# A change to a kernel

A Trainium2 kernel in raw Bass. Each change is traced through the code before it is run; then its result is given, and at the end why.

## The inputs

From the reference program:

~~~python
D_MODEL = 1024
BATCH = 1
SEQ = 128
DEPTH = 1
DEC_BATCH = 1
DEC_SEQ = 256
PAST_LEN = 128
GRID_W = 64
D_MIX = D_MODEL
D_RNN = D_MIX // 2
D_FOURIER = D_MIX - D_RNN
RNN_HEADS = 8
RNN_HEAD_DIM = D_RNN // RNN_HEADS
CONV_W = 4
CONV_LEFT = 2
RG_C = 8.0
FOURIER_GROUPS = 4
FOURIER_GROUP_DIM = D_FOURIER // FOURIER_GROUPS
D_IN = 2 * D_RNN + D_FOURIER
N_GROUPS = 4
EXPERTS_PER_GROUP = 4
N_EXPERTS = N_GROUPS * EXPERTS_PER_GROUP
TOP_K = 2
D_EXPERT = D_MODEL // 2
ALPHA = (2.0 * DEPTH) ** 0.25
BETA = (8.0 * DEPTH) ** -0.25
LN_EPS = 1e-5
N_MOD = 6
kernel_name = "hybrid_rglru_fnet_hmoe_flow_step"
~~~

The reference program's inputs, by name, type and shape:

~~~text
x_prompt: float32 [1, 128, 1024]
x_sample: float32 [1, 256, 1024]
state_rglru: float32 [1, 1, 2, 512]
c: float32 [1, 1024]
c_ctx: float32 [1024]
ln_in_g: float32 [1024]
ln_in_b: float32 [1024]
w_ada: float32 [1, 1024, 6144]
b_ada: float32 [1, 6144]
w_in: float32 [1, 1024, 1536]
conv_w: float32 [1, 4, 512]
conv_b: float32 [1, 512]
rg_wa: float32 [1, 2, 8, 64, 64]
rg_ba: float32 [1, 2, 512]
rg_wi: float32 [1, 2, 8, 64, 64]
rg_bi: float32 [1, 2, 512]
rg_lam: float32 [1, 2, 512]
fn_w: float32 [1, 4, 128, 128]
fn_b: float32 [1, 512]
w_out: float32 [1, 1024, 1024]
ln1_g: float32 [1, 1024]
ln1_b: float32 [1, 1024]
router_g_w: float32 [1, 1024, 4]
router_g_b: float32 [1, 4]
router_e_w: float32 [1, 1024, 16]
router_e_b: float32 [1, 16]
ex_w_gate: float32 [1, 16, 1024, 512]
ex_w_up: float32 [1, 16, 1024, 512]
ex_w_down: float32 [1, 16, 512, 1024]
ln2_g: float32 [1, 1024]
ln2_b: float32 [1, 1024]
~~~

## The kernel

This version passes the check below. Parts that the changes do not touch are left out, as marked.

~~~python
from contextlib import ExitStack
import numpy as np
import concourse.bass as bass
from concourse import mybir
F32 = mybir.dt.float32
F32R = mybir.dt.float32r
BF16 = mybir.dt.bfloat16
I32 = mybir.dt.int32
ALU = mybir.AluOpType
ACT = mybir.ActivationFunctionType
AX = mybir.AxisListType
P = 128
D = 1024
# ... lines 14 to 17 left out
NT = TOK // P
# ... lines 19 to 21 left out
NE = 16
# ... lines 23 to 27 left out
ALPHA = 2.0 ** 0.25
# ... lines 29 to 39 left out
CAP = P
PASSES = TOK // CAP
NSLOT = 2 * TOK
HS = NSLOT // 2
XCOL = NSLOT + CAP
NU = 3 * NE
LAST = NE - 1
# ... lines 47 to 59 left out
B_BA, B_BI, B_LAM, B_ST, B_FB, NB = 0, 8, 16, 24, 32, 36
SH1, SC1, G1, SH2, SC2, G2 = range(6)
def constants():
# ... lines 63 to 68 left out
    for pb in range(PASSES):
        c[:, C_ROW + 1 + pb] = np.arange(P) + pb * CAP
# ... lines 71 to 92 left out
def build(nc, t):
    ctx = ExitStack()
    with ctx:
# ... lines 96 to 103 left out
        xn = at("xn", o, [P, NT, D])
# ... lines 105 to 123 left out
        stat = keep("stat", [P, NT, 16])
# ... lines 125 to 149 left out
        assert end <= base + nc.sbuf_bytes_remaining
# ... lines 151 to 155 left out
        assert 12288 + KD // 2 * XCOL * 4 <= 26624 and KD // 2 * XCOL * 4 <= 16384
        xs = [at("xs0", A0 + 26624, [P, KD, CAP]), at("xs1", A0 + 30720, [P, KD, CAP])]
        sg = at("sg", A0 + 34816, [P, FE])
        hid = at("hid", A0 + 36864, [P, FE])
        hTs = at("hTs", A0 + 38912, [P, KF, CAP])
        selT = [at("selT0", A0 + 40960, [P, TOK], F32R), at("selT1", A0 + 70016, [P, TOK], F32R)]
        y12 = at("y12", A0 + 43008, [P, NT, D])
# ... lines 163 to 168 left out
        g2r = at("g2r", rows0 + 4 * D * 4, [P, 2, D])
        ln2 = at("ln2", rows0 + 6 * D * 4, [P, 2, D])
        hT = at("hT", B0, [P, KD, W])
        mixT = at("mixT", B0 + 6272, [P, CR, TOK])
        FTs = at("FTs", B0 + KD * W * 4, [P, 2, TOK])
        rtmp = at("rtmp", B0 + KD * W * 4, [P, 2, W])
        assert KD * W * 4 + 2 * W * 4 <= RB and 6272 + CR * TOK * 4 <= KD * W * 4 and B0 + RB == rows0
        o = B0 + RB
        gr = at("gr", o, [P, CR, W]); o += CR * W * 4
        xf = at("xf", o, [P, FG, W]); o += FG * W * 4
        Z = at("Z", o, [P, 2, NT, 2 * P]); o += 2 * NT * 2 * P * 4
        dft = at("dft", o, [P, NDFT]); o += NDFT * 4
        fnw = at("fnw", o, [P, FG, P]); o += FG * P * 4
        hfb = at("hfb", o, [P, 2, W]); o += 2 * W * 4
        assert o <= end
        rows = at("rows", rows0, [P, 8, D])
        o = A0
        gtmp = at("gtmp", o, [P, 3, 4, W])
        pos = at("pos", o, [P, 2, D])
        o += max(3 * 4 * W * 4, 2 * D * 4)
        xc = at("xc", o, [P, CR, W]); o += CR * W * 4
        xpad = at("xpad", o, [P, CR, XW + 1]); o += CR * (XW + 1) * 4
        lnin = at("lnin", o, [P, 2, D])
        wbd = at("wbd", o, [P, 16, P]); o += 16 * P * 4
        assert o <= B0, (o, B0)
        yfs = at("yfs", A0, [P, CR, TOK])
        rowA = at("rowA", B0 + 2 * RB, [P, P])
        rowB = at("rowB", B0 + 2 * RB + P * 4, [P, P])
        PS = ctx.enter_context(nc.psum_tensor("PS", [P, 8, 512], F32))
        s = {n: sem(n) for n in (
            "const_in iota_in rowA_in rowB_in lnin_in wbd_in smallw_in ln1_in ln2_in rtr_in cols_ps "
            "cols_sb cond_done zeroed ln_xhat xT_ps xT_sb mrow_sb modT_ps mod_sb h_done win_ps win_sb "
            "conv_done gate_ps gate_act rec_v mult_done q_done ta_done sq_done scan_done gelu_t gelu_th "
            "gelu_done yr_done z_ps z_sb f_ps f_sb yf_ps yf_sb row_ps row_sb mix_ps x1n "
            "x1_done h2_done mod2_done h2hi h2lo h2T_ps h2T_sb lg_ps assign_done rank_ps route_done "
            "pos_pool p1_used state_done st_ps st_row st_out tri_done dve_step act_step pool_step "
            "pw_done selA_done sel_done prow_ps prow_sb disp_ps disp_sb tail0 io_done comb_done "
# ... lines 206 to 212 stand in the diff
        ring_in = [sem(f"ring_in{k}") for k in range(SLOTS)]
        def unit3(buf, n=512):
            return buf[:, :].rearrange("p (k n) -> p k n", n=n)
        def need(eng, name, value):
            if isinstance(value, int) and value <= 0:
                return
            eng.wait_ge(s[name], value)
        def p1_loaded(eng, u):
            slot = (u + 1) % RING
            eng.wait_ge(ring_in[slot], 16 * ((u + 1) // RING + (slot > 0)))
        block = ctx.enter_context(nc.Block())
        ada = t["w_ada"][0].rearrange("(k p) n -> p k n", p=P)
        win = t["w_in"][0].rearrange("(k p) n -> p k n", p=P)
        wout = t["w_out"][0].rearrange("(k p) n -> p k n", p=P)
        p1_units = ([(ada, SH1 * D), (ada, SC1 * D), (win, 0), (ada, SH1 * D + 512), (ada, SC1 * D + 512)]
                    + [(win, 1024), (win, 512)]
                    + [(ada, G1 * D), (ada, G1 * D + 512), (ada, SH2 * D), (ada, SH2 * D + 512),
                       (ada, SC2 * D), (ada, SC2 * D + 512)]
                    + [(wout, 0), (wout, 512)] + [(ada, G2 * D), (ada, G2 * D + 512)])
        WIN_UNIT = [2, 5, 6]
        used_before = {RING: 1, RING + 1: 2, RING + 2: 5, RING + 3: 5}
        GATE_WITHIN = {5: 1, 6: 3, 7: 4, 8: 6}
        GATE_AFTER = {4: 0, 5: 2, 7: 5, 8: 7}
        ADA = [(SH1, 0), (SC1, 0), (SH1, 1), (SC1, 1), (G1, 0), (G1, 1), (SH2, 0), (SH2, 1), (SC2, 0), (SC2, 1),
               (G2, 0), (G2, 1)]
        ADA_GROUPS = [2, 4, 6, 10, 12]
        ADA_UNIT = [0, 1, 3, 4, 7, 8, 9, 10, 11, 12, 15, 16]
        ADA_COUNT = [1, 2, 3, 4, 8, 9, 10, 11, 12, 13, 16, 17]
        ABANK = [6, 6, 4, 6] + [6, 4] * 3 + [6, 6]
        experts = [
            t["ex_w_gate"][0].rearrange("e (k p) n -> p e k n", p=P),
            t["ex_w_up"][0].rearrange("e (k p) n -> p e k n", p=P),
            t["ex_w_down"][0].rearrange("e (k p) n -> p e k n", p=P),
        ]
        ring_base = [sum(1 for u in range(NP1) if (u + 1) % RING == k) if k < RING else 0 for k in range(SLOTS)]
        def unit(e, j):
            if j < 2:
                return j if e == 0 else 3 * e - 1 + j
            return min(3 * e + 4, NU - 1)
        order = sorted((unit(e, j), e, j) for e in range(NE) for j in range(3))
        def loaded(eng, v):
            eng.wait_ge(ring_in[v % SLOTS], 16 * (ring_base[v % SLOTS] + v // SLOTS + 1))
        def weights(v, n=512):
            return unit3(ring[v % SLOTS], n)
        def used(eng, v):
            need(eng, "unit_used", v + 1)
        def tokens_of(eng, e):
            return eng.value_load(cnt[0:1, 1 + e:2 + e], min_val=0, max_val=TOK)
        def fork(eng, n, few, many):
            with eng.If(n > HALF):
                many()
            with eng.Else():
                few()
        def most_of(eng):
            return eng.value_load(cnt[0:1, 0:1], min_val=0, max_val=TOK)
        def overflow(eng, most, body):
            with eng.If(most > CAP):
                with eng.Fori(1, PASSES) as pb:
                    with eng.If(most > pb * CAP):
                        with eng.Fori(0, NE) as e:
# ... lines 273 to 279 stand in the diff
        def y_parts(e):
            return (yh2, yl2) if e == LAST else (yh, yl)
        @block.sync
        def _(sp):
            for i in range(NT):
                tokens = t["x_prompt"][0] if i == 0 else t["x_sample"][0, (i - 1) * P:i * P]
                sp.dma_start(xn[:, i, :], tokens).then_inc(x_in[i], 16)
                if i > 0:
                    sp.dma_start(pos[:, i - 1, :], t["pos"][(i - 1) * P:i * P]).then_inc(pos_in[i - 1], 16)
            for u, (src, c0) in enumerate(p1_units):
                if u >= RING:
                    sp.wait_ge(s["p1_used"], used_before.get(u, u + 1 - RING))
                sp.dma_start(unit3(ring[(u + 1) % RING]), src[:, :, c0:c0 + 512]).then_inc(ring_in[(u + 1) % RING], 16)
                if u == 6:
                    sp.wait_ge(s["zeroed"], 1)
                    for gi, n in enumerate(("rg_wa", "rg_wi")):
                        for h in range(2):
                            sp.dma_start(wbd[64 * h:64 * h + 64, 8 * gi:8 * gi + 8, 64 * h:64 * h + 64],
                                         t[n][0].rearrange("d (c q) i j -> q i (d c) j", q=2)[h]).then_inc(s["wbd_in"], 16)
                    sp.dma_start(fnw[:, :, :], t["fn_w"][0].rearrange("g i j -> i g j")).then_inc(s["smallw_in"], 16)
                    sp.dma_start(dft[:, :], t["dft"]).then_inc(s["smallw_in"], 16)
                if u == 12:
                    sp.dma_start(cst[:, C_IOTA:], t["const"][:, C_IOTA:]).then_inc(s["iota_in"], 16)
            for v, e, j in order:
                if v < RING:
                    sp.wait_ge(s["p1_used"], NP1 + 1 - RING + v)
                elif v < SLOTS:
                    sp.wait_ge(s["x1_done"], NT)
                else:
                    sp.wait_ge(s["unit_used"], v - SLOTS + 1)
                sp.dma_start(weights(v, D if j == 2 else 512), experts[j][:, e]).then_inc(ring_in[v % SLOTS], 16)
            sp.wait_ge(s["unit_used"], NU - SLOTS + 1)
            for r, n in enumerate(("ln2_g", "ln2_b")):
                sp.dma_start(ln2[:, r, :], t[n].partition_broadcast(P)).then_inc(s["ln2_in"], 16)
            sp.wait_ge(s["route_done"], 1)
            most = most_of(sp)
            def again(k, pb, e):
                sp.wait_ge(s["ov_acc"], k * NT + 1)
                for j in range(3):
                    sp.dma_start(unit3(ring[j], D if j == 2 else 512),
                                 experts[j][:, bass.ds(e, 1)].rearrange("p a k n -> p (a k) n")).then_inc(s["ov_in"], 16)
            overflow(sp, most, again)
            for i in range(NT):
                sp.wait_ge(s["fin_done"], i + 1)
                dst = t["y_prompt"][0] if i == 0 else t["y_sample"][0, (i - 1) * P:i * P]
                sp.dma_start(dst, y12[:, i, :]).then_inc(s["out_done"], 16)
            sp.wait_ge(s["out_done"], 16 * NT)
        @block.scalar
        def _(act):
            n_step = [0]
            def root(n):
                i = n % NT
                act.wait_ge(s["var_done"], n + 1)
                act.activation(stat[:, i, 13:14], stat[:, i, 13:14], ACT.Sqrt).then_inc(s["root_done"], 1)
            def link(ins):
                n_step[0] += 1
                ins.then_inc(s["act_step"], 1)
                act.wait_ge(s["act_step"], n_step[0])
            act.dma_start(rowA[0:NA, :], t["colsA"]).then_inc(s["rowA_in"], 16)
            act.dma_start(cst[:, 0:C_IOTA], t["const"][:, 0:C_IOTA]).then_inc(s["const_in"], 16)
            act.dma_start(rowB[0:NB, :], t["colsB"]).then_inc(s["rowB_in"], 16)
            act.wait_ge(s["cols_sb"], 1)
            for q, c0 in enumerate((A_CTX, A_C)):
                act.activation(cond[:, :, q], cols[:, c0:c0 + KD], ACT.Exp, scale=-1.0).then_inc(s["cond_done"], 1)
            act.activation(spl[:, 0, :], cols[:, NA + B_LAM:NA + B_LAM + 8], ACT.Abs).then_inc(s["act_step"], 1)
            n_step[0] += 1
            act.wait_ge(s["act_step"], n_step[0])
            act.activation(spl[:, 1, :], spl[:, 0, :], ACT.Exp, scale=-1.0).then_inc(s["cond_done"], 1)
            def ada_rows(n):
                act.wait_ge(s["p1_used"], ADA_COUNT[n])
                need(act, "modT_ps", n)
                act.copy(mrow[:, :], PS[:, ABANK[n], :]).then_inc(s["mrow_sb"], 1)
            def x_cols(i):
                if i == 0:
                    act.wait_ge(s["zeroed"], 3)
                for hf in range(2):
                    act.wait_ge(s["xT_ps"], 2 * i + hf + 1)
                    act.copy(hT[:, 4 * hf:4 * hf + 4, TC[i]:TC[i] + P],
                             PS[:, 2 * i + hf, :].rearrange("p (k n) -> p k n", n=P)).then_inc(s["xT_sb"], 1)
            root(0)
            x_cols(0)
            root(1)
            x_cols(1)
# ... lines 363 to 393 left out
            for w in range(12):
# ... lines 395 to 404 left out
                elif w < 8:
# ... lines 406 to 470 left out
            def x_in(e):
# ... lines 472 to 483 left out
                def many():
                    act.copy(dst[:, 0:KD // 2, :], xTa[:, :, bass.ds(off, CAP)])
                    act.copy(dst[:, KD // 2:, :], xTb[:, :, bass.ds(off, CAP)]).then_inc(s["xs_ready"], 1)
# ... lines 487 to 503 left out
            def y_out(e):
                used(act, unit(e, 2))
                if e < LAST:
# ... lines 507 to 517 left out
            def g2_copy(n):
                if n == 0:
                    used(act, unit(NE - 2, 0))
                act.wait_ge(s["g2_ps"], n + 1)
                act.copy(g2r[:, n // 2, (n % 2) * 512:(n % 2 + 1) * 512], PS[:, 7, :]).then_inc(s["g2_sb"], 1)
# ... lines 523 to 537 left out
            most = most_of(act)
            def again(k, pb, e):
                off = act.value_load(cnt[0:1, bass.ds(pb * NE + e + 1 + NE, 1)], min_val=0, max_val=NSLOT)
                act.wait_ge(s["ov_acc"], k * NT + 1)
                act.copy(xs[0][:, 0:KD // 2, :], xTa[:, :, bass.ds(off, CAP)])
                act.copy(xs[0][:, KD // 2:, :], xTb[:, :, bass.ds(off, CAP)]).then_inc(s["ov_xs"], 1)
# ... lines 544 to 549 left out
            overflow(act, most, again)
# ... lines 551 to 553 left out
        def _(dve):
            n_step = [0]
            n_norm = [0]
            def step(ins):
                n_step[0] += 1
                ins.then_inc(s["dve_step"], 1)
            def link(ins):
                step(ins)
                dve.wait_ge(s["dve_step"], n_step[0])
            def norm_var(x, st):
                step(dve.bn_stats(st[:, 0:6], x[:, 0:512]))
                link(dve.bn_stats(st[:, 6:12], x[:, 512:1024]))
                link(dve.bn_aggr(st[:, 12:14], st[:, 0:12].rearrange("p (a b) -> p a b", b=6)))
                dve.tensor_scalar(st[:, 13:14], st[:, 13:14], LN_EPS, None, ALU.add).then_inc(s["var_done"], 1)
            def norm_root(st):
                n_norm[0] += 1
                dve.wait_ge(s["root_done"], n_norm[0])
                link(dve.reciprocal(st[:, 13:14], st[:, 13:14]))
            def norm_stats(x, st):
                norm_var(x, st)
                norm_root(st)
# ... lines 575 to 585 left out
            for i in range(NT):
                dve.wait_ge(x_in[i], 16)
                if i > 0:
                    dve.wait_ge(pos_in[i - 1], 16)
                    link(dve.tensor_tensor(xn[:, i, :], xn[:, i, :], pos[:, i - 1, :], ALU.add))
                norm_stats(xn[:, i, :], stat[:, i, :])
                dve.tensor_scalar(xn[:, i, :], xn[:, i, :], stat[:, i, 12:13], stat[:, i, 13:14],
                                  ALU.subtract, ALU.mult).then_inc(s["ln_xhat"], 1)
# ... lines 594 to 615 left out
            def modulate(hf):
# ... lines 617 to 629 left out
                for k in range(k0, k0 + 4):
                    for q, (c0, n) in enumerate(SEG):
                        last = dve.tensor_scalar(hT[:, k, c0:c0 + n], hT[:, k, c0:c0 + n], cmod[:, 0, k, q:q + 1],
                                                 cmod[:, 1, k, q:q + 1], ALU.mult, ALU.add)
                    last.then_inc(s["h_done"], 1)
# ... lines 635 to 638 left out
            for c in range(CR):
                dve.wait_ge(s["win_sb"], c + 1)
                for k in range(4):
# ... lines 642 to 645 left out
                    elif k < 3:
# ... lines 647 to 651 left out
            for b in range(2):
# ... lines 653 to 662 left out
                for it in range(4 * b, 4 * b + 4):
                    c, d = it // 2, it % 2
                    for n, (c0, m) in enumerate(SEG):
                        st = cols[:, NA + B_ST + 4 * d + c:NA + B_ST + 4 * d + c + 1] if n else 0.0
# ... lines 667 to 669 left out
                        sc_ = dve.tensor_tensor_scan(h_, a_, b_, st, ALU.mult, ALU.add)
# ... lines 671 to 674 left out
                    dve.wait_ge(s["dve_step"], n_step[0])
# ... lines 676 to 691 left out
            for c in range(CR):
# ... lines 693 to 696 left out
                dve.wait_ge(s["dve_step"], n_step[0])
                dve.nop().then_inc(s["yr_done"], 1)
# ... lines 699 to 710 left out
            for i in range(NT):
                link(dve.tensor_tensor(xn[:, i, :], xn[:, i, :], lnin[:, 0, :], ALU.mult))
                step(dve.tensor_tensor(xn[:, i, :], xn[:, i, :], lnin[:, 1, :], ALU.add))
            dve.wait_ge(s["row_sb"], 2)
            dve.wait_ge(s["dve_step"], n_step[0])
            def low_part(i):
                dve.wait_ge(s["h2hi"], i + 1)
                dve.wait_ge(s["h2_done"], i + 1)
                dve.tensor_tensor(h2L[:, i, :], tts[i], h2H[:, i, :].bitcast(F32), ALU.subtract).then_inc(s["h2lo"], 1)
            for i in range(NT):
# ... lines 721 to 724 left out
                x, m = xn[:, i, :], tts[i]
                link(dve.tensor_tensor(m, PS[:, 2 * i:2 * i + 2, :].rearrange("p a n -> p (a n)"),
                                       rows[:, 1 if i else 0, :], ALU.mult))
                link(dve.scalar_tensor_tensor(out=x, in0=x, scalar=ALPHA, in1=m, op0=ALU.mult, op1=ALU.add))
                norm_var(x, stat[:, i, :])
# ... lines 730 to 732 left out
                step(dve.scalar_tensor_tensor(out=m, in0=x, scalar=stat[:, i, 12:13], in1=rows[:, 2 + q, :],
                                              op0=ALU.subtract, op1=ALU.mult))
                norm_root(stat[:, i, :])
                dve.scalar_tensor_tensor(out=m, in0=m, scalar=stat[:, i, 13:14], in1=rows[:, 4 + q, :],
                                         op0=ALU.mult, op1=ALU.add).then_inc(s["h2_done"], 1)
                dve.tensor_scalar(x, x, stat[:, i, 12:13], stat[:, i, 13:14], ALU.subtract, ALU.mult)\
# ... lines 739 to 761 left out
            link(dve.tensor_tensor(rt[:, 5, :, 0:NG], gl, wide(rs[:, 0, :], NG), ALU.subtract))
# ... lines 763 to 773 left out
            dve.tensor_tensor(rs[:, 4, :], rs[:, 2, :], rs[:, 1, :], ALU.subtract).then_inc(s["assign_done"], 1)
            link(dve.tensor_tensor_scan(rt[:, 3].rearrange("p i e -> p (i e)"), cst[:, C_SEG:C_SEG + NT * NE],
                                        rt[:, 4].rearrange("p i e -> p (i e)"), 0.0, ALU.mult, ALU.add))
            dve.tensor_tensor(before16[:, :, :], rt[:, 3], rt[:, 4], ALU.subtract).then_inc(s["assign_done"], 1)
# ... lines 778 to 783 left out
            dve.wait_ge(s["dve_step"], n_step[0] - 1)
            step(dve.tensor_reduce(pw[:, 0, :], rt[:, 3], AX.X, ALU.add))
            step(dve.tensor_reduce(pw[:, 1, :], rt[:, 4], AX.X, ALU.add))
            dve.wait_ge(s["dve_step"], n_step[0])
            dve.nop().then_inc(s["pw_done"], 1)
# ... lines 789 to 812 left out
            for pb in range(PASSES):
                step(dve.tensor_scalar(cnt[:, 1 + NE + pb * NE:1 + NE + (pb + 1) * NE], off, float(pb * CAP),
                                       float(NSLOT), ALU.add, ALU.min))
            dve.wait_ge(s["dve_step"], n_step[0])
            dve.nop().then_inc(s["route_done"], 1)
# ... lines 818 to 861 left out
                    dve.tensor_scalar(seltmp[:, :], Prow[:, 0, :], io[:, q, e:e + 1], None, ALU.is_equal)\
                        .then_inc(s["selA2"], 1)
                    dve.wait_ge(s["selA2"], e + 1)
                    dve.scalar_tensor_tensor(out=selT[e % 2][:, :], in0=Prow[:, 1, :], scalar=io[:, q, e:e + 1],
                                             in1=seltmp[:, :], op0=ALU.is_equal, op1=ALU.add).then_inc(s["selT_done"], 1)
                fork(dve, counts[e], lambda: rows_of(0), lambda: rows_of(1))
            def y_low(e):
                dve.wait_ge(s["yh_done"], e + 1)
                high, low = y_parts(e)
                fork(dve, counts[e],
                     lambda: dve.tensor_tensor(low[:, 0:512], PS[:, 3, :], high[:, 0:512].bitcast(F32), ALU.subtract)
                     .then_inc(s["yl_done"], 1),
                     lambda: dve.tensor_tensor(low[:, :], PS[:, 3:5, :].rearrange("p a n -> p (a n)"),
                                               high[:, :].bitcast(F32), ALU.subtract).then_inc(s["yl_done"], 1))
            def gather(e, i):
                dve.wait_ge(s["c_ps"], NT * e + i + 1)
                b = c_banks(e, i)
                src = PS[:, b:b + 2, :].rearrange("p a n -> p (a n)")
                if e == 0:
                    dve.tensor_scalar(y12[:, i, :], src, comb[:, i, e:e + 1], None, ALU.mult).then_inc(s["acc_done"], 1)
                else:
                    dve.wait_ge(s["acc_done"], NT * (e - 1) + i + 1)
                    dve.scalar_tensor_tensor(out=y12[:, i, :], in0=src, scalar=comb[:, i, e:e + 1], in1=y12[:, i, :],
                                             op0=ALU.mult, op1=ALU.add).then_inc(s["acc_done"], 1)
            def settle(i):
                m = y12[:, i, :]
                if i == 0:
                    dve.wait_ge(s["g2_sb"], 4)
                dve.wait_ge(s["acc_done"], NT * (LAST - 1) + i + 1)
                link(dve.tensor_tensor(m, m, g2r[:, 1 if i else 0, :], ALU.mult))
                step(dve.scalar_tensor_tensor(out=m, in0=xn[:, i, :], scalar=ALPHA, in1=m, op0=ALU.mult, op1=ALU.add))
            def gather_z(e, i):
                b = c_banks(e, i)
                dve.wait_ge(s["c_ps"], NT * e + i + 1)
                dve.wait_ge(s["dve_step"], n_step[0])
                dve.scalar_tensor_tensor(out=gsum[:, :], in0=PS[:, b:b + 2, :].rearrange("p a n -> p (a n)"),
# ... lines 898 to 903 stand in the diff
            for e in range(LAST):
                silu(e + 1)
                if e:
                    gather(e - 1, 0)
                hidden(e + 1)
                choose(e)
                if e:
                    gather(e - 1, 1)
                if e == LAST - 1:
                    choose(LAST)
                y_low(e)
# ... lines 915 to 931 stand in the diff
                                         op0=ALU.add, op1=ALU.mult).then_inc(s["ov_silu"], 1)
                dve.wait_ge(s["ov_silu"], k + 1)
                dve.wait_ge(s["ov_u"], k + 1)
                dve.scalar_tensor_tensor(out=hid[:, :], in0=sg[:, :], scalar=0.5, in1=PS[:, 1, :],
                                         op0=ALU.mult, op1=ALU.mult).then_inc(s["ov_hid"], 1)
                row = io[:, bass.ds(pb + 1, 1), bass.ds(e, 1)].rearrange("p a b -> p (a b)")
                dve.tensor_scalar(seltmp[:, :], Prow[:, 0, :], row, None, ALU.is_equal).then_inc(s["ov_selA"], 1)
                dve.wait_ge(s["ov_selA"], k + 1)
                dve.scalar_tensor_tensor(out=selT[0][:, :], in0=Prow[:, 1, :], scalar=row,
                                         in1=seltmp[:, :], op0=ALU.is_equal, op1=ALU.add).then_inc(s["ov_sel"], 1)
                dve.wait_ge(s["ov_yh"], k + 1)
                dve.tensor_tensor(yl[:, :], PS[:, 3:5, :].rearrange("p a n -> p (a n)"),
                                  yh[:, :].bitcast(F32), ALU.subtract).then_inc(s["ov_yl"], 1)
                for i in range(NT):
                    dve.wait_ge(s["ov_c"], k * NT + i + 1)
                    dve.wait_ge(s["ov_acc"], k * NT + i + 1)
                    dve.scalar_tensor_tensor(out=gsum[:, :], in0=PS[:, 5:7, :].rearrange("p a n -> p (a n)"),
                                             scalar=comb[:, i, bass.ds(e, 1)], in1=g2r[:, 1 if i else 0, :],
# ... lines 950 to 971 stand in the diff
            def link(ins):
                n_step[0] += 1
                ins.then_inc(s["pool_step"], 1)
                pool.wait_ge(s["pool_step"], n_step[0])
            pool.memset(wbd[:, :, :], 0.0).then_inc(s["zeroed"], 1)
            pool.memset(cond32[:, :, :], 0.0).then_inc(s["zeroed"], 1)
            pool.memset(xpad[:, :, 0:2], 0.0)
            pool.memset(xpad[:, :, 2 + W:XW], 0.0)
            pool.memset(hT[:, :, SEQ:SEQ + 3], 0.0)
            pool.memset(hT[:, :, W - 1:W], 0.0).then_inc(s["zeroed"], 1)
            def q_item(it):
                pool.wait_ge(s["gate_act"], it + 1)
                g = gtmp[:, 1, it % 4]
                link(pool.tensor_scalar(g, g, 1.0, None, ALU.add))
                pool.tensor_tensor(g, g, xc[:, it // 2, :], ALU.mult).then_inc(s["q_done"], 1)
            pool.wait_ge(s["conv_done"], CR)
            for it in range(8):
                q_item(it)
            for c in range(CR):
                tg, g = xpad[:, c, 0:W], gr[:, c, :]
                pool.wait_ge(s["win_sb"], 8 + c + 1)
                link(pool.tensor_tensor(tg, g, g, ALU.mult))
                link(pool.tensor_scalar(tg, tg, 0.044715, 1.0, ALU.mult, ALU.add))
                pool.tensor_tensor(tg, tg, g, ALU.mult).then_inc(s["gelu_t"], 1)
                pool.wait_ge(s["gelu_th"], c + 1)
                link(pool.tensor_scalar(tg, tg, 1.0, None, ALU.add))
                pool.tensor_tensor(g, g, tg, ALU.mult).then_inc(s["gelu_done"], 1)
            pool.dma_start(wr[:, :, 0:NG], t["router_g_w"][0].rearrange("(k p) n -> p k n", p=P)).then_inc(s["rtr_in"], 16)
            pool.dma_start(wr[:, :, NG:], t["router_e_w"][0].rearrange("(k p) n -> p k n", p=P)).then_inc(s["rtr_in"], 16)
            pool.dma_start(rb[:, 0:NG], t["router_g_b"].partition_broadcast(P)).then_inc(s["rtr_in"], 16)
            pool.dma_start(rb[:, NG:], t["router_e_b"].partition_broadcast(P)).then_inc(s["rtr_in"], 16)
            pool.wait_ge(s["ln1_in"], 32)
            for i in range(NT):
                pool.wait_ge(s["x1n"], i + 1)
                link(pool.tensor_tensor(xn[:, i, :], xn[:, i, :], rows[:, 6, :], ALU.mult))
                pool.tensor_tensor(xn[:, i, :], xn[:, i, :], rows[:, 7, :], ALU.add).then_inc(s["x1_done"], 1)
            pool.wait_ge(s["st_row"], 1)
            pool.dma_start(t["new_state"], strow[0:2 * CR, :]).then_inc(s["st_out"], 16)
            pool.wait_ge(s["st_out"], 16)
            pool.wait_ge(s["lg_ps"], 1)
# ... lines 1012 to 1017 stand in the diff
            pe.wait_ge(s["const_in"], 16)
            pe.wait_ge(s["rowA_in"], 16)
            pe.transpose(PS[:, 0, 0:NA], rowA[0:NA, :], cst[0:NA, C_ID:C_ID + NA])
            pe.wait_ge(s["rowB_in"], 16)
            pe.transpose(PS[:, 0, NA:NA + NB], rowB[0:NB, :], cst[0:NB, C_ID:C_ID + NB]).then_inc(s["cols_ps"], 1)
            def ada_sums(n, u):
                p1_loaded(pe, u)
                w = unit3(ring[(u + 1) % RING])
                if n == 2:
                    pe.wait_ge(s["xT_sb"], 6)
                elif n == 5:
                    pe.wait_ge(s["mrow_sb"], 4)
                elif n:
                    pe.wait_ge(s["mrow_sb"], {1: 1, 3: 2, 4: 4}.get(n, n - 1 if n < 10 else n))
                for k in range(KD):
                    j = k % 4
                    mm = pe.matmul(PS[32 * j:32 * j + 32, ABANK[n], :], cond32[:, k, :], w[:, k, :],
                                   start=(k < 4), stop=(k >= 4))
                mm.then_inc(s["p1_used"], 1)
            def ada_cols(n):
                c0 = ADA[n][0] * KD + 4 * ADA[n][1]
                if n in ADA_GROUPS:
                    pe.wait_ge(s["mod_sb"], n)
                pe.wait_ge(s["mrow_sb"], n + 1)
                for q in range(4):
                    mm = pe.matmul(PS[:, 7, 2 * (c0 + q):2 * (c0 + q) + 2], mrow[:, q * P:(q + 1) * P],
                                   cst[:, C_SUM:C_SUM + 2], start=True, stop=True)
                mm.then_inc(s["modT_ps"], 1)
            pe.wait_ge(s["cond_done"], 6)
            def x_cols(i):
                pe.wait_ge(s["ln_xhat"], i + 1)
                if i == 0:
                    pe.wait_ge(s["cols_sb"], 1)
                for k in range(KD):
                    mm = pe.transpose(PS[:, 2 * i + k // 4, (k % 4) * P:(k % 4 + 1) * P], xn[:, i, k * P:(k + 1) * P], ident)
                    if k % 4 == 3:
# ... lines 1054 to 1165 left out
            for i in range(NT):
                for h in range(2):
                    if i == 0:
                        p1_loaded(pe, 13 + h)
                    for n, c in enumerate((4, 5, 6, 7, 0, 1, 2, 3)):
# ... lines 1171 to 1177 left out
                        elif n == KD - 1 and h == 1:
# ... lines 1179 to 1270 left out
                if e == 0:
                    pe.wait_ge(s["prow_sb"], 1)
                def tiles(n):
                    for c in range(n):
                        mm = pe.transpose(PS[:, 2, c * P:(c + 1) * P], hid[:, c * P:(c + 1) * P], ident)
                    mm.then_inc(s["ht_ps"], 1)
                fork(pe, counts[e], lambda: tiles(2), lambda: tiles(4))
            def project_out(e):
                v = unit(e, 2)
                pe.wait_ge(s["hts_done"], e + 1)
                need(pe, "yh_done", e)
                need(pe, "yl_done", e)
                loaded(pe, v)
                w = weights(v, D)
                def few():
                    for f in range(KF):
                        x = hTs[:, f % 2, HALF * (f // 2):HALF * (f // 2 + 1)]
                        for h in range(2):
                            mm = pe.matmul(PS[HALF * h:HALF * (h + 1), 3, :], x, w[:, f, h * 512:(h + 1) * 512],
                                           start=(f == 0), stop=(f == KF - 1))
                    mm.then_inc(s["unit_used"], 1)
                def many():
                    for f in range(KF):
                        for h in range(2):
                            mm = pe.matmul(PS[:, 3 + h, :], hTs[:, f, :], w[:, f, h * 512:(h + 1) * 512],
                                           start=(f == 0), stop=(f == KF - 1))
                    mm.then_inc(s["unit_used"], 1)
                fork(pe, counts[e], few, many)
            def combine(e, i):
                if i == 0:
                    pe.wait_ge(s["yh_done"], e + 1)
                    pe.wait_ge(s["yl_done"], e + 1)
                    pe.wait_ge(s["selT_done"], e + 1)
                if e < LAST - 1:
                    need(pe, "acc_done", NT * e + i)
                elif e == LAST - 1:
                    if i == 0:
# ... lines 1308 to 1315 stand in the diff
                def few():
                    for q, part in enumerate(parts):
                        for h in range(2):
                            mm = pe.matmul(PS[:, b + h, :], m[HALF * h:HALF * (h + 1), i * P:(i + 1) * P],
                                           part[HALF * h:HALF * (h + 1), 0:512], start=(q == 0), stop=(q == 1))
                    mm.then_inc(s["c_ps"], 1)
                def many():
                    for q, part in enumerate(parts):
                        for h in range(2):
                            mm = pe.matmul(PS[:, b + h, :], m[:, i * P:(i + 1) * P], part[:, h * 512:(h + 1) * 512],
                                           start=(q == 0), stop=(q == 1))
                    mm.then_inc(s["c_ps"], 1)
                fork(pe, counts[e], few, many)
            def g2_row(n):
                need(pe, "g2_sb", n)
                for k in range(KF):
                    mm = pe.matmul(PS[:, 7, k * P:(k + 1) * P],
                                   modT[:, G2 * KD + 4 * (n % 2) + k, n // 2:n // 2 + 1].broadcast_to([P, P]), ident,
                                   start=True, stop=True)
                mm.then_inc(s["g2_ps"], 1)
            pe.wait_ge(s["route_done"], 1)
            project_in(0, 0)
            project_in(0, 1)
            for e in range(LAST):
                project_in(e + 1, 0)
                if e:
                    combine(e - 1, 0)
                if e == G2_AT:
                    g2_row(0)
                turn(e)
                if e == G2_AT:
                    g2_row(1)
                project_in(e + 1, 1)
                if e:
                    combine(e - 1, 1)
                if e == G2_AT:
                    g2_row(2)
                project_out(e)
                if e:
                    combine(e - 1, 2)
                if e == G2_AT:
                    g2_row(3)
# ... lines 1358 to 1365 stand in the diff
            def again(k, pb, e):
                pe.wait_ge(s["ov_xs"], k + 1)
                pe.wait_ge(s["ov_in"], k * 48 + 48)
                for j in range(2):
                    w = unit3(ring[j])
                    for c in range(KD):
                        mm = pe.matmul(PS[:, j, :], xs[0][:, c, :], w[:, c, :], start=(c == 0), stop=(c == KD - 1))
                    mm.then_inc(s["ov_u" if j else "ov_g"], 1)
                pe.wait_ge(s["ov_hid"], k + 1)
                for c in range(KF):
                    mm = pe.transpose(PS[:, 2, c * P:(c + 1) * P], hid[:, c * P:(c + 1) * P], ident)
                mm.then_inc(s["ov_ht"], 1)
                pe.wait_ge(s["ov_hts"], k + 1)
                w = unit3(ring[2], D)
                for f in range(KF):
                    for h in range(2):
                        mm = pe.matmul(PS[:, 3 + h, :], hTs[:, f, :], w[:, f, h * 512:(h + 1) * 512],
                                       start=(f == 0), stop=(f == KF - 1))
                mm.then_inc(s["ov_y"], 1)
                pe.wait_ge(s["ov_sel"], k + 1)
                pe.wait_ge(s["ov_yl"], k + 1)
                for i in range(NT):
                    pe.wait_ge(s["ov_acc"], k * NT + i + 1)
                    for part in (yh, yl):
                        for h in range(2):
                            mm = pe.matmul(PS[:, 5 + h, :], selT[0][:, i * P:(i + 1) * P],
                                           part[:, h * 512:(h + 1) * 512], start=(part is yh), stop=(part is yl))
                    mm.then_inc(s["ov_c"], 1)
            overflow(pe, most, again)
_INS = ["x_prompt", "x_sample", "w_ada", "w_in", "rg_wa", "rg_wi", "fn_w", "w_out", "router_g_w", "router_e_w",
        "router_g_b", "router_e_b", "ex_w_gate", "ex_w_up", "ex_w_down", "ln1_g", "ln1_b", "ln2_g", "ln2_b"]
_COLS_A = ["c", "c_ctx", "b_ada", "ln_in_g", "ln_in_b", "conv_w", "conv_b", "ln1_g", "ln1_b"]
_COLS_B = ["rg_ba", "rg_bi", "rg_lam", "state_rglru", "fn_b"]
def kernel(**inputs):
    import concourse.bacc as _bacc
    from concourse.bass_utils import run_bass_kernel_spmd as _run
# ... lines 1402 to 1420 left out
~~~

## The check

Each version is built for the chip and then run in the instruction-level simulator with its race detector on. The run must end, and the outputs must be finite and agree with the reference within bounds. A version can fail by a data race, a semaphore race, a deadlock, NaN or inf, wrong values, a read of memory that it has not written, or a refusal by the build. The simulator fills memory that was never written with NaN and refuses most reads of bytes that still belong to an earlier tile. The race detector takes semaphore waits and drains, with what follows from them, as order. Queue order serves between TensorE's matmuls and transposes, except in the row-tile case below; on another engine it does not order a compute instruction's write after an earlier compute instruction's read, whatever the distance. It also counts as data races, when nothing orders them, two engines on one PSUM bank and 32-partition quadrant, reads included; two matmuls from different row tiles of one tiling mode into one bank and quadrant; and two Pool instructions in which different Q7 cores both read or both write the same 16 partitions, the cores being counted from each operand's start partition. A wait on an engine's compute instruction covers its earlier compute instructions. Most reads of SBUF or PSUM bytes last written under another tensor's name are refused, padding included.

## Change 1, to the kernel above

~~~diff
--- before.py
+++ after.py
@@ -206,7 +206,7 @@
             "unit_used xs_ready sg_done silu_done hid_done ht_ps hts_done yh_done yl_done selA2 selT_done "
             "c_ps acc_done main_done ov_in ov_xs ov_g ov_u ov_sg ov_silu ov_hid ov_ht ov_hts ov_y ov_yh "
             "ov_yl ov_selA ov_sel ov_c ov_part ov_acc "
-            "g2_ps g2_sb fin_done "
+            "g2_ps g2_sb fin_done settled norm0_ready "
             "out_done var_done root_done").split()}
         pos_in = [sem(f"pos_in{i}") for i in range(NT - 1)]
         x_in = [sem(f"x_in{i}") for i in range(NT)]
@@ -273,7 +273,7 @@
                             body(pb * NE + e - NE, pb, e)
         def c_banks(e, i):
             if e == LAST:
-                return (5, 0, 3)[i]
+                return (5, 3, 0)[i]
             if e == LAST - 1:
                 return (0, 5, 0)[i]
             return 5
@@ -898,6 +898,8 @@
                                          scalar=comb[:, i, e:e + 1], in1=g2r[:, 1 if i else 0, :],
                                          op0=ALU.mult, op1=ALU.mult).then_inc(s["acc_done"], 1)
                 dve.wait_ge(s["acc_done"], NT * e + i + 1)
+                if i == NT - 1:
+                    dve.wait_ge(s["settled"], 1)
                 step(dve.tensor_tensor(y12[:, i, :], y12[:, i, :], gsum[:, :], ALU.add))
             silu(0)
             hidden(0)
@@ -915,17 +917,12 @@
                 if e:
                     gather(e - 1, 2)
             gather(LAST - 1, 0)
+            gather(LAST - 1, 1)
             settle(0)
+            settle(1)
             y_low(LAST)
-            gather(LAST - 1, 1)
             gather(LAST - 1, 2)
-            settle(1)
-            settle(2)
             most = most_of(dve)
-            for i in range(NT):
-                gather_z(LAST, i)
-            dve.wait_ge(s["dve_step"], n_step[0])
-            dve.nop().then_inc(s["ov_acc"], 1)
             def again(k, pb, e):
                 dve.wait_ge(s["ov_sg"], k + 1)
                 dve.scalar_tensor_tensor(out=sg[:, :], in0=sg[:, :], scalar=1.0, in1=PS[:, 0, :],
@@ -950,22 +947,51 @@
                                              op0=ALU.mult, op1=ALU.mult).then_inc(s["ov_part"], 1)
                     dve.wait_ge(s["ov_part"], k * NT + i + 1)
                     dve.tensor_tensor(y12[:, i, :], y12[:, i, :], gsum[:, :], ALU.add).then_inc(s["ov_acc"], 1)
-            overflow(dve, most, again)
             def spread(i):
                 st, m = stat[:, i, :], y12[:, i, :]
-                if i == 0:
-                    dve.wait_ge(s["ln2_in"], 32)
                 step(dve.scalar_tensor_tensor(out=m, in0=m, scalar=st[:, 12:13], in1=ln2[:, 0, :],
                                               op0=ALU.subtract, op1=ALU.mult))
                 norm_root(st)
                 dve.scalar_tensor_tensor(out=m, in0=m, scalar=st[:, 13:14], in1=ln2[:, 1, :],
                                          op0=ALU.mult, op1=ALU.add).then_inc(s["fin_done"], 1)
-            norm_var(y12[:, 0, :], stat[:, 0, :])
-            norm_var(y12[:, 1, :], stat[:, 1, :])
-            spread(0)
-            norm_var(y12[:, 2, :], stat[:, 2, :])
-            spread(1)
-            spread(2)
+            def xhat(i):
+                st, m = stat[:, i, :], y12[:, i, :]
+                norm_root(st)
+                dve.tensor_scalar(m, m, st[:, 12:13], st[:, 13:14], ALU.subtract, ALU.mult).then_inc(s["norm0_ready"], 1)
+            def end_var(i):
+                dve.wait_ge(s["dve_step"], n_step[0])
+                norm_var(y12[:, i, :], stat[:, i, :])
+            def plain():
+                gather_z(LAST, 0)
+                end_var(0)
+                gather_z(LAST, 1)
+                xhat(0)
+                end_var(1)
+                gather_z(LAST, 2)
+                xhat(1)
+                end_var(2)
+                spread(2)
+            def with_overflow():
+                for i in range(NT):
+                    gather_z(LAST, i)
+                dve.wait_ge(s["dve_step"], n_step[0])
+                dve.nop().then_inc(s["ov_acc"], 1)
+                overflow(dve, most, again)
+                for i in range(NT):
+                    end_var(i)
+                    if i < NT - 1:
+                        xhat(i)
+                    else:
+                        spread(i)
+            dve.wait_ge(s["ln2_in"], 32)
+            before = n_step[0], n_norm[0]
+            with dve.If(most < CAP + 1):
+                plain()
+            counted = n_step[0], n_norm[0]
+            n_step[0], n_norm[0] = before
+            with dve.Else():
+                with_overflow()
+            assert counted == (n_step[0], n_norm[0])
         @block.gpsimd
         def _(pool):
             n_step = [0]
@@ -1012,6 +1038,18 @@
             pool.wait_ge(s["h2lo"], NT)
             pool.memset(xTa[:, :, NSLOT:], 0.0)
             pool.memset(xTb[:, :, NSLOT:], 0.0).then_inc(s["tail0"], 1)
+            last = NT - 1
+            pool.wait_ge(s["x1_done"], NT)
+            link(pool.tensor_scalar(xn[:, last, :], xn[:, last, :], ALPHA, None, ALU.mult))
+            pool.wait_ge(s["g2_sb"], 4)
+            pool.wait_ge(s["acc_done"], NT * LAST)
+            link(pool.tensor_tensor(y12[:, last, :], y12[:, last, :], g2r[:, 1, :], ALU.mult))
+            pool.tensor_tensor(y12[:, last, :], y12[:, last, :], xn[:, last, :], ALU.add).then_inc(s["settled"], 1)
+            pool.wait_ge(s["ln2_in"], 32)
+            for i in range(NT - 1):
+                pool.wait_ge(s["norm0_ready"], i + 1)
+                link(pool.tensor_tensor(y12[:, i, :], y12[:, i, :], ln2[:, 0, :], ALU.mult))
+                pool.tensor_tensor(y12[:, i, :], y12[:, i, :], ln2[:, 1, :], ALU.add).then_inc(s["fin_done"], 1)
         @block.tensor
         def _(pe):
             ident = cst[:, C_ID:C_ID + P]
@@ -1308,8 +1346,10 @@
                         pe.wait_ge(s["hid_done"], NE)
                     else:
                         pe.wait_ge(s["acc_done"], NT * e + i - 1)
-                elif i < NT - 1:
-                    pe.wait_ge(s["acc_done"], NT * e + i - 1)
+                elif i == 0:
+                    pe.wait_ge(s["acc_done"], NT * e - 1)
+                elif i == NT - 1:
+                    pe.wait_ge(s["acc_done"], NT * e)
                 m = selT[e % 2]
                 b = c_banks(e, i)
                 parts = y_parts(e)
@@ -1358,8 +1398,8 @@
             turn(LAST)
             combine(LAST - 1, 0)
             most = most_of(pe)
+            combine(LAST - 1, 1)
             project_out(LAST)
-            combine(LAST - 1, 1)
             combine(LAST - 1, 2)
             for i in range(NT):
                 combine(LAST, i)
~~~

### Trace

1. Hunks in the diff's order.
   - Names: semaphores `settled` and `norm0_ready` are added.
   - `c_banks`: for `LAST` the start banks become (5, 3, 0).
   - `gather_z`: tile `NT - 1` waits `settled` >= 1 before its add into `y12`.
   - DVE tail order: `gather(LAST-1,1)` and `settle(1)` move before `y_low(LAST)`, and `settle(2)` goes. The unconditional `gather_z` loop and the `ov_acc` nop also go.
   - DVE finish: `xhat`, `end_var`, `plain` and `with_overflow` under If/Else. `xhat` increments `norm0_ready`, and only tile 2 goes through `spread`.
   - Pool: it settles `y12[:, 2]`, scaling `xn[:, 2]` and reading `g2r`. It then applies `ln2` to tiles 0 and 1 with increments of `fin_done`.
   - PE `combine`: new `acc_done` waits for `LAST`.
   - PE tail: `combine(LAST-1,1)` moves before `project_out(LAST)`.

2. Sizes. `io_out` is three tiles, as `t["x_prompt"][0] if i == 0` plus two sample tiles of 256 rows give NT = 3. LAST = 15. `acc_done` reaches 45 after `gather(14,2)` and 48 after the last `gather_z`.

3. Banks of the last combines. Does `combine(15,0)` overwrite banks 5-6 while they are still read? Expert 14 uses start banks (0, 5, 0). `combine(15,0)` waits `acc_done` >= 3*15-1 = 44, so `gather(14,1)` has finished with banks 5-6. `combine(15,1)` writes banks 3-4. Their readers are the yh copy and `y_low(15)`, and the `i == 0` block waits `yh_done` >= 16 and `yl_done` >= 16 on the same queue. `combine(15,2)` writes banks 0-1 after `acc_done` >= 45, which is `gather(14,2)`. `gather_z` reads through the same `c_banks`. Closed.

4. Moved `combine(14,1)`. Its wait is `acc_done` >= 42+1-1 = 42, which is `gather(13,2)`, the last reader of banks 5-6 before it. `combine(14,2)` waits 43, `gather(14,0)` out of banks 0-1. DVE now takes `gather(14,0)`, `gather(14,1)`, `settle(0)`, `settle(1)`, then `y_low(15)`. PE needs none of the later ones for `combine(14,1)`, and `project_out(15)` waits on `hts_done`, `yh_done` >= 15 and `yl_done` >= 15, all from earlier experts or the scalar engine. `settle(0)` waits `g2_sb` 4, which comes from `g2_row(3)` inside the loop. The full scalar `y_out` body is left out, but no cycle shows in the printed lines.

5. Pool's settle of tile 2. Can it touch `y12[:, 2]` while DVE writes it? `pool.wait_ge(s["acc_done"], NT * LAST)` is 45, exactly `gather(14,2)`. DVE's next access to that tile is the add of `gather_z(15,2)`, behind `dve.wait_ge(s["settled"], 1)`. The `gsum` product before it touches only `gsum` and PSUM. `g2r` is written by four copies, covered by `g2_sb` >= 4, and is only read afterwards. `xn[:, 2]` is Pool's own x1 output, covered by `x1_done` >= 3. `settle` on DVE now reads `xn` tiles 0 and 1 only. The arithmetic is y*g2 + ALPHA*x1, as before. Each dependent Pool pair has `link`, all operands are SBUF from partition 0, so the Q7 rule is met. DVE's `gather(14,2)` precedes the `settled` wait, so there is no cycle.

6. The branches. Step counts in `plain`: 3 from `gather_z`, 9 from three `norm_var`, 3 from `norm_root`, 1 from `spread`, giving 16; `n_norm` rises by 3. In `with_overflow`: 3 + 9 + 3 + 1 = 16 and again 3. `again` uses no `step`, so the assert holds. Conditions `most < 129` and `most > 128` complement each other. Without overflow, nobody waits on `ov_acc`, because all those waits sit inside `overflow`. With overflow the nop gives 1, and k = 0, i = 0 needs 1. Closed.

7. DVE data inside `plain`. `gsum` is rewritten only after `dve.wait_ge(s["dve_step"], n_step[0])`, which includes the previous add. `end_var` waits the add before `bn_stats`. The two `bn_stats` are covered by the second's `link`, so `xhat` overwrites `y12` after those reads completed. `xhat` waits `root_done`, then links the reciprocal. The root order 0, 1, 2 matches `i = n % NT`. `ln2` is covered by `ln2_in` >= 32 on both DVE and Pool. Pool touches tile i only after `norm0_ready` >= i+1, and only DVE increments that semaphore, in order 0, 1.

8. `fin_done`. Who raises it, and who waits? Pool raises it after tile 0 and tile 1: `pool.tensor_tensor(... ln2[:, 1, :], ALU.add).then_inc(s["fin_done"], 1)`. DVE raises it after tile 2 in `spread(2)`. SP runs `sp.wait_ge(s["fin_done"], i + 1)` and then stores `y12[:, i, :]`. SP takes value 1 to mean tile 0, value 2 to mean tile 1, value 3 to mean tile 2.
   Does anything hold DVE's increment behind Pool's two? After `xhat(0)`, DVE runs `end_var(1)`, `gather_z(15,2)`, `xhat(1)`, `end_var(2)`, `spread(2)`. Its waits are `dve_step`, `c_ps`, `acc_done`, `settled`, `root_done`. `settled` comes from Pool before its `norm0_ready` loop, so it covers neither Pool `fin_done`. `root_done` comes from the scalar engine, which waits `var_done` from DVE. No wait names anything Pool does in its final loop. The order tile 0, tile 1, tile 2 is therefore not established.

9. Values by hand. Pool finishes tile 0: `fin_done` = 1, and SP stores tile 0. From `xhat(1)`, Pool has two 1024-wide two-input ops for tile 1, and may still be busy with tile 0. DVE has `norm_var` and two `scalar_tensor_tensor` ops for tile 2, plus the root. If DVE finishes first, `fin_done` = 2 from tile 2. SP then passes `wait_ge(fin_done, 2)` and stores `y12[:, 1]` while Pool still writes it. Even value 1 can come from DVE as far as the waits go. The Trainium skill's overview page says engines run in parallel and synchronize only through semaphores, so no queue order helps. The overflow branch has the same shape: `xhat(0)`, `xhat(1)`, then `spread(2)`, with Pool unawaited.

10. Could the earlier version's scheme excuse this? There all three increments came from DVE `spread` 0, 1, 2, so the count named the tile. Splitting them over two engines removes that. The final value 3 is safe, since all three are needed; values 1 and 2 are not.

11. Weighing. Banks, deadlock, counts and the Pool settle close. The remaining fault is that the waits on `fin_done` at 1 and 2 can be met by either Pool's or DVE's increment. That ambiguity exists on every schedule, since it is a missing order. The unordered store of `y12[:, 1]` against Pool's write is its consequence and would otherwise appear as a data race. Stale output values need an unlucky timing. The forecast is a semaphore race on `fin_done`.

Verdict before the run: it fails with a semaphore race (chance of passing: 6 in 100).

### Result

The version failed with a semaphore race.

~~~text
SemaphoreRace: DVE (I-3166) increments semaphore 210:fin_done from 2 to 3 and is not ordered after SP (I-325)'s wait for it >= 1, which can be met by Pool (I-3429) (incremented it to 1) and also by this update: on hardware the wait may pass after either.
~~~

## Trying a fix

Step 8 found this fault: DVE's increment of `fin_done` from 2 to 3 is `spread(2)`, unordered after SP's wait for >= 1, which Pool's first increment should meet. Tile 2 needs its own semaphore; making DVE wait for Pool would also serve, but joins two independent finishes.

~~~diff
--- before.py
+++ after.py
@@ -207,5 +207,5 @@
             "c_ps acc_done main_done ov_in ov_xs ov_g ov_u ov_sg ov_silu ov_hid ov_ht ov_hts ov_y ov_yh "
             "ov_yl ov_selA ov_sel ov_c ov_part ov_acc "
-            "g2_ps g2_sb fin_done settled norm0_ready "
+            "g2_ps g2_sb fin_done fin_last settled norm0_ready "
             "out_done var_done root_done").split()}
         pos_in = [sem(f"pos_in{i}") for i in range(NT - 1)]
@@ -321,5 +321,8 @@
             overflow(sp, most, again)
             for i in range(NT):
-                sp.wait_ge(s["fin_done"], i + 1)
+                if i < NT - 1:
+                    sp.wait_ge(s["fin_done"], i + 1)
+                else:
+                    sp.wait_ge(s["fin_last"], 1)
                 dst = t["y_prompt"][0] if i == 0 else t["y_sample"][0, (i - 1) * P:i * P]
                 sp.dma_start(dst, y12[:, i, :]).then_inc(s["out_done"], 16)
@@ -954,5 +957,5 @@
                 norm_root(st)
                 dve.scalar_tensor_tensor(out=m, in0=m, scalar=st[:, 13:14], in1=ln2[:, 1, :],
-                                         op0=ALU.mult, op1=ALU.add).then_inc(s["fin_done"], 1)
+                                         op0=ALU.mult, op1=ALU.add).then_inc(s["fin_last"], 1)
             def xhat(i):
                 st, m = stat[:, i, :], y12[:, i, :]
~~~

`fin_done` is now raised only by Pool, for tile 0 and then tile 1, with linked instructions between the increments. `fin_last` is raised once, by DVE in whichever branch runs, and SP waits for it only before storing tile 2. One more semaphore is allocated, which should fit. A second fault hidden behind this message is the main risk; the waits on `settled`, `norm0_ready` and `acc_done` each have one raising engine. Chance of passing: 88 in 100.

The patched version passed the check.

The run confirms that the tile 2 completion on `fin_last` removes the race and that no further fault shows in the check; the patched version was not run on a chip. The patch cures the fault. It adds one semaphore and gives up no part of the change, and DVE's finish still does not wait for Pool's. The three edits were tested together, so none is proven alone. The printed lines show no other place to mend.

## Why change 1 failed

For a wait for at least a count on a semaphore that every increment raises by 1, as here, an increment that the wait did not count is safe only if it is ordered after the wait or after the increments that were counted; DVE's was ordered after neither. The message states that the increment is not ordered after the wait and that either update can meet it. The code shows that no wait orders it after Pool's first increment. Before the change DVE alone raised `fin_done`, in tile order.

A chip would be exposed too. The Trainium skill's overview page says engines run in parallel and synchronize only through semaphores, so an early DVE increment lets SP store `y12[:, 0]` or `y12[:, 1]` before Pool finishes. That timing is not run.

The trace in hindsight. The forecast was right, and steps 8 and 9 decided it. Step 2's "`io_out` is three tiles" names a buffer not in the printed code; the buffer is `y12`, `[P, NT, D]`. NT = 3 agrees with SEQ 128 plus DEC_SEQ 256 over 128, though the `TOK` line is left out. Step 5 is wrong that the product before the `settled` wait "touches only `gsum` and PSUM": it also reads `comb` and `g2r`. The slip is harmless, since Pool only reads `g2r` there and touches no `comb`. Recounted and correct: waits 42, 43, 44 and 45, 16 steps per branch, and three norms. Step 4 partly rests on the left-out `y_out` body. The patched version keeps the rearranged banks, branches and Pool settle, and the check found no fault in them on the path that the run took. One run takes only one side of DVE's `If`, so the other side rests on the reading of the code. The early store of `y12[:, 1]` in step 9 is not run; the patched version does not allow it.

To carry over. When part of a finishing loop moves to a second engine, list every engine that increments the completion semaphore. For each wait on it, check that every increment that the wait does not count is ordered after the wait or after the increments that it counts, or give each engine its own semaphore.
